# A change to a kernel

A Trainium2 kernel in Tile. Each change is traced through the code before it is run; then its result is given, and at the end why.

## The inputs

From the reference program:

~~~python
D_MODEL = 1024
BATCH = 1
SEQ = 1024
DEPTH = 1
DEC_BATCH = 1
DEC_SEQ = 32
PAST_LEN = 128
CHUNK = 64
N_PAST_CHUNKS = 8
ATT_HEADS = 8
ATT_HEAD_DIM = 64
ATT_WIDTH = ATT_HEADS * ATT_HEAD_DIM
MAX_REL = 256
REL_SIZE = MAX_REL + CHUNK
M_HEADS = 4
M_HEAD_DIM = 128
M_WIDTH = M_HEADS * M_HEAD_DIM
CONV_W = 4
D_FF = -(-8 * D_MODEL // (3 * 256)) * 256
IN_WIDTH = 3 * ATT_WIDTH + 4 * M_WIDTH + 2 * M_HEADS + 2 * D_MODEL
EPS = 1e-6
NEG = -1e30
kernel_name = 'hybrid_stream_bandattn_mlstm_step'
_drawn_inputs = setup_inputs
def setup_inputs(seed: int = 0) -> dict:
    key = jax.random.key(seed)
    ks = jax.random.split(key, 32)
    f32 = jnp.float32
    D = D_MODEL
    def nrm(k, shape, scale):
        return jax.random.normal(k, shape, f32) * scale
    pc = min(N_PAST_CHUNKS * CHUNK, PAST_LEN)
    b_if = jnp.concatenate([
        nrm(ks[14], (DEPTH, M_HEADS), 0.1),
        jnp.linspace(3.0, 6.0, M_HEADS, dtype=f32)[None, :] + nrm(ks[15], (DEPTH, M_HEADS), 0.1),
    ], axis=-1)
    return {
        'x_prompt': nrm(ks[0], (BATCH, SEQ, D), 1.0),
        'x_sample': nrm(ks[1], (DEC_BATCH, DEC_SEQ, D), 1.0),
        'cache_k': nrm(ks[2], (DEPTH, DEC_BATCH, pc, ATT_HEADS, ATT_HEAD_DIM), 1.0),
        'cache_v': nrm(ks[3], (DEPTH, DEC_BATCH, pc, ATT_HEADS, ATT_HEAD_DIM), 1.0),
        'state_conv': nrm(ks[4], (DEPTH, DEC_BATCH, CONV_W - 1, 2 * M_WIDTH), 1.0),
        'state_C': nrm(ks[5], (DEPTH, DEC_BATCH, M_HEADS, M_HEAD_DIM, M_HEAD_DIM), 1.0),
        'state_n': nrm(ks[6], (DEPTH, DEC_BATCH, M_HEADS, M_HEAD_DIM), 1.0),
        'state_m': nrm(ks[7], (DEPTH, DEC_BATCH, M_HEADS), 1.0),
        'c_prompt': nrm(ks[8], (BATCH, D), 1.0),
        'c_sample': nrm(ks[9], (DEC_BATCH, D), 1.0),
        'w_ada': nrm(ks[10], (DEPTH, D, 6 * D), 0.5 * D ** -0.5),
        'b_ada': nrm(ks[11], (DEPTH, 6 * D), 0.02),
        'g_mix': 1.0 + nrm(ks[12], (DEPTH, D), 0.02),
        'w_in': nrm(ks[13], (DEPTH, D, IN_WIDTH), D ** -0.5),
        'b_if': b_if,
        'conv_w': nrm(ks[16], (DEPTH, CONV_W, 2 * M_WIDTH), CONV_W ** -0.5),
        'conv_b': nrm(ks[17], (DEPTH, 2 * M_WIDTH), 0.02),
        'rel_bias': nrm(ks[18], (DEPTH, ATT_HEADS, REL_SIZE), 0.5),
        'mh_gain': 1.0 + nrm(ks[19], (DEPTH, M_WIDTH), 0.02),
        'w_br_att': nrm(ks[20], (DEPTH, ATT_WIDTH, D), ATT_WIDTH ** -0.5),
        'w_br_mlstm': nrm(ks[21], (DEPTH, M_WIDTH, D), M_WIDTH ** -0.5),
        'w_out': nrm(ks[22], (DEPTH, D, D), D ** -0.5),
        'g_ffn': 1.0 + nrm(ks[23], (DEPTH, D), 0.02),
        'w_gate_up': nrm(ks[24], (DEPTH, D, 2 * D_FF), D ** -0.5),
        'w_down': nrm(ks[25], (DEPTH, D_FF, D), D_FF ** -0.5),
        'g_final': 1.0 + nrm(ks[26], (D,), 0.02),
    }
def setup_inputs(seed=0):
    import zlib
    import numpy as np
    out = dict(_drawn_inputs(seed))
    spreads = {}
    factors = {'cache_k': 3.1, 'rel_bias': 4.908, 'mh_gain': 28.668, 'g_ffn': 8.0, 'g_final': 7.47}
    for name, (base, spread) in spreads.items():
        noise = np.random.default_rng([zlib.crc32(name.encode()), seed]).standard_normal(out[name].shape)
        drawn = base * np.exp(spread * noise) if base else spread * noise
        out[name] = jnp.asarray(drawn.astype(out[name].dtype))
    for name, factor in factors.items():
        out[name] = (out[name] * factor).astype(out[name].dtype)
    return out
~~~

## The kernel

This version passes the check below. Parts that the changes do not touch are left out, as marked.

~~~python
from contextlib import ExitStack
import concourse.bass as bass
import concourse.tile as tile
from concourse import mybir
from concourse.masks import make_identity
from concourse._compat import with_exitstack
F32 = mybir.dt.float32
F32R = mybir.dt.float32r
BF16 = mybir.dt.bfloat16
AF = mybir.ActivationFunctionType
ALU = mybir.AluOpType
ENG = mybir.EngineType
PSUM = bass.MemoryType.PSUM
DRAM = bass.MemoryType.DRAM
P = 128
D = 1024
S = 1024
TS = 32
T = S + TS
NT = 352
TILES = [(0, NT), (NT, 2 * NT), (2 * NT, 3 * NT)]
KD = D // P
H = 8
DH = 64
# ... lines 25 to 27 left out
EPS = 1e-6
# ... lines 29 to 31 left out
NB = 9
NC = NB * MH
QA, KA, VA, QM, KM, VM, OM, GT, GA, GM = 0, 512, 1024, 1536, 2048, 2560, 3072, 3584, 3592, 4616
R_ADA, R_GMIX, R_GFFN, R_GAIN, R_CW, R_CB, R_C = 0, 48, 56, 64, 68, 100, 108
PASSES = ((0, 0), (1, 0), (0, 1))
ROWS = ((slice(0, DH), slice(DH, P)), (slice(DH, P), slice(0, DH)))
def col_segments(lo, hi):
    out = []
    if lo < S:
        out.append((0, lo, min(hi, S)))
    if hi > S:
        out.append((1, max(lo, S), hi))
    return out
class Weights:
    def __init__(self):
        self.blocks = []
        self.loaded = self.split_n = self.done = 0
        self.ahead = 2
# ... lines 50 to 52 left out
    def advance(self):
        blocks = self.blocks
        n = len(blocks)
        while self.done < n and blocks[self.done][2] == 0:
            self.done += 1
        while True:
            room = self.split_n < min(n, self.done + self.ahead) and self.split_n < self.loaded - (self.loaded < n)
            if room and blocks[self.split_n] is self.hold:
                return
            if room and sum(x[4] for x in blocks[self.done:self.split_n + 1]) <= 4:
                x = blocks[self.split_n]
                x[3] = x[1](x[3])
                self.split_n += 1
            elif self.loaded < min(n, self.split_n + 3):
                x = blocks[self.loaded]
                x[3] = x[0]()
                self.loaded += 1
            else:
                return
    def load(self, n):
        while self.loaded < n:
            x = self.blocks[self.loaded]
            x[3] = x[0]()
            self.loaded += 1
    def use(self, w):
        self.advance()
        assert any(w is x for x in self.blocks[self.done:self.split_n])
# ... lines 80 to 82 left out
class Side:
# ... lines 84 to 97 left out
    def tick(self):
        for job in list(self.jobs):
            job[2] += job[1]
            while job[2] >= 1.0 and job in self.jobs:
                job[2] -= 1.0
                self.step(job)
    def drain(self, job):
        while job in self.jobs:
            self.step(job)
    def flush(self, n=1 << 30):
        while self.later and n:
            self.later.pop(0)()
            n -= 1
@with_exitstack
# ... lines 112 to 118 stand in the diff
    dbg=None,
):
# ... lines 121 to 128 stand in the diff
    wraw = ctx.enter_context(tc.tile_pool(name="wraw", bufs=3))
    wsp = ctx.enter_context(tc.tile_pool(name="wsp", bufs=4))
    tmp = ctx.enter_context(tc.tile_pool(name="tmp", bufs=4))
    dr = ctx.enter_context(tc.tile_pool(name="scratch", bufs=1, space=DRAM))
# ... lines 133 to 139 left out
    def nm(s):
        uid[0] += 1
        return f"{s}_{uid[0]}"
    def slot(shape, dt=F32):
        return slots.tile(shape, dt, tag="s", name=nm("s"))
    def tmpt(shape=(P, T), dt=F32):
        return tmp.tile(list(shape), dt, tag="t", name=nm("t"))
    def mmt():
        return mm.tile([P, 512], F32, tag="mm", name=nm("mm"))
    def ps_s():
        return ps.tile([P, 1024], F32, tag="S", name=nm("psS"))
    def ps_t():
        return ps.tile([P, 1024], F32, tag="PT", name=nm("psT"))
    def ps_v():
        return ps.tile([P, 512], F32, tag="pv", name=nm("psV"))
    def f(ap):
        return ap.bitcast(F32)
    side = Side()
    W = Weights()
    ident = cp.tile([P, P], F32, name="ident")
    make_identity(nc, ident)
    ones = cp.tile([P, 2], F32, name="ones")
# ... lines 162 to 183 stand in the diff
        at, i = base, 0
        while i < len(widths):
            pt = mmt()
            o, start = 0, at
            while i < len(widths) and o + widths[i] <= 512:
                n = widths[i]
                pe.transpose(pt[:, o:o + n], col[:n, i:i + 1].to_broadcast([n, P]), ident[:n, :n])
                o += n
# ... lines 192 to 324 stand in the diff
        act.activation(dst[:, 0], src, AF.Copy)
        eng.tensor_tensor(dst[:, 1], src, f(dst[:, 0]), op=ALU.subtract)
    def weight(parts, nk, uses=3, home=None):
        def load():
            raw = wraw.tile([P, KD, P], F32, tag="wraw", name=nm("wraw"))
            k = 0
            for src in parts:
                n = src.shape[0] // P
                sp.dma_start(raw[:, k:k + n], src.rearrange("(k p) c -> p k c", p=P))
                k += n
            return raw
        def split(raw):
            if home is slots:
                t = slot([P, 2, KD, P], F32R)
# ... lines 339 to 345 left out
        return [load, split, uses, None, 0 if home is slots else -(-nk // 4)]
    def unit(w, w0, xt, lo, hi, last=True):
        wt = W.use(w)
        pt = mmt()
        n = len(xt)
        for k in range(n):
            for q, (a, b) in enumerate(PASSES):
                pe.matmul(pt[:, :hi - lo], wt[(w0 + k) // 4][:, a, (w0 + k) % 4], xt[k][:, b, lo:hi],
                          start=(k == 0 and q == 0), stop=(k == n - 1 and q == 2))
            if k % 2 == 0 and k:
                side.flush(1)
            if k % 2 == 1:
                side.tick()
        if last:
# ... lines 360 to 428 stand in the diff
    ap_ = att_cm.__enter__()
    ya_d = dr.tile([4, P, T], F32, name="ya_d")
    rb_d = dr.tile([H, P, FLEN], F32, name="rb_d")
    g_d = dr.tile([16, P, T], F32, name="g_d")
    m_d = dr.tile([NC, P], F32, name="m_d")
    def w_cols(c0, home=None):
        return weight([w_in[:, c0:c0 + P]], KD, 3, home)
    plan = []
    att_q, att_k, att_v, vst_t, kf_t, vf_t = {}, {}, {}, {}, {}, {}
    def k_block(hp):
        w = w_cols(KA + hp * P)
        def run():
            kt = att_k[hp] = slot([P, 2, T], F32R)
            kf = ap_.tile([P, T - 512], F32, tag="kf", name=nm("kf"), bufs=1)
            for lo, hi, pt in units(w):
# ... lines 444 to 454 left out
        run.w = w
        return run
    def sample_tail(src, out, hp):
        pt = mmt()
# ... lines 459 to 467 left out
    def v_block(hp):
        w = w_cols(VA + hp * P)
        def run():
# ... lines 471 to 480 left out
        run.w = w
        return run
    def split_heads(dst, src, eng=None):
        hi, lo = (dst[:, :, :, 0], dst[:, :, :, 1]) if len(dst.shape) == 5 else (dst[:, :, 0], dst[:, :, 1])
# ... lines 485 to 488 left out
        dve.tensor_tensor(lo, src, f(hi), op=ALU.subtract)
# ... lines 490 to 492 left out
        pt = mmt()
# ... lines 494 to 499 left out
    def v_sample(hp, vf):
        vst = vst_t[hp] = ap_.tile([TS, 2, 2, DH], F32R, tag="vst", name=nm("vst"))
        stg = sample_tail(vf[:, S:T], new_v_s, hp)
        split_heads(vst, stg.rearrange("p (h d) -> p h d", h=2), dve)
    def low_queries(hp, lo, hi):
        for hh, (u, v) in enumerate(ROWS):
            dve.tensor_tensor(q_low[0][u, hh, lo:hi], q_raw[hp][u, lo:hi], f(att_q[hp][u, hh, lo:hi]), op=ALU.subtract)
    def q_block(hp):
        w = w_cols(QA + hp * P, None if hp else slots)
        def run():
            qt = att_q[hp] = slot([P, 2, T], F32R)
            raw = q_raw[hp] = tmpt()
            if hp == 0:
                ada_load(0)
                ql = slot([P, 2, T], F32R)
# ... lines 515 to 522 stand in the diff
                for hh, (u, v) in enumerate(ROWS):
                    pool.tensor_scalar(qt[v, hh, lo:hi], f(qt[u, hh, lo:hi]), 1.0, 1.0, op0=ALU.mult, op1=ALU.mult)
                if hp == 0:
                    low_queries(hp, lo, hi)
        run.w = w
        return run
    def gate_block(g, j):
        w = w_cols((GA, GM)[g] + j * P)
        def run():
            raw = tmpt()
            for lo, hi in TILES:
                pt = unit(w, 0, hs, lo, hi)
                act.activation(raw[:, lo:hi], pt, AF.Copy)
            sp.dma_start(g_d[2 * j + g], raw)
        run.w = w
        return run
    ckv_t = []
# ... lines 540 to 547 left out
    def cache_kv(ckv):
        t = slot([P, 2, 2, 512], F32R)
        cv = t[:, 0].rearrange("p s c -> p (s c)").rearrange("p (h s d) -> p h s d", s=2, d=DH)
        ck = t[:, 1].rearrange("p s (g t) -> p s g t", g=4)
        k4 = ckv[:, 0].rearrange("p (g t) -> p g t", g=4)
        for hh, (u, v) in enumerate(ROWS):
            act.activation(ck[u, hh], k4[u], AF.Copy)
        for hh, (u, v) in enumerate(ROWS):
            dve.tensor_tensor(ck[v, hh], k4[u], f(ck[u, hh]), op=ALU.subtract)
        split_heads(cv, ckv[:, 1].rearrange("p (h d) -> p h d", d=DH), dve)
        ckv_t.extend([ck, cv])
    def rel_bias_tile(h):
        bt = ap_.tile([P, WIN], F32, tag="bias", name=nm("bias"))
        base = rb_d[h]
        sp.dma_start(bt, bass.AP(base.tensor, base.offset + 127, [[FLEN - 1, P], [1, WIN]]))
        pool.memset(bt[0:64, 576:640], -BIG)
# ... lines 564 to 571 stand in the diff
        yield
        yaT = tmpt()
        bts = {}
        yps = {}
        def scores(it):
# ... lines 577 to 581 left out
            st = ap_.tile([P, WIN], F32, tag="st", name=nm("st"), bufs=3)
            mx = ap_.tile([P, 4], F32, tag="mx", name=nm("mx"), bufs=4)
            if qi < 8:
# ... lines 585 to 588 left out
                for o, a, b in parts:
                    for i, x in enumerate((qt, ql)):
                        pe.matmul(sc[:, o:o + b - a], x[:, hh, q0:q0 + P], kt[:, hh, k0 + a:k0 + b],
                                  start=(i == 0), stop=(i == 1))
                so, bi, sv = st[:, :w], bt[:, WIN - w:], sc[:, :w]
                if len(parts) == 2:
                    so = so.rearrange("p (a b) -> p a b", a=2)
# ... lines 596 to 602 stand in the diff
                so, bi, sv = st[:n, :w], bt[:n, 384:384 + w], sc[:n, :w]
            dve.tensor_tensor_reduce(so, sv, bi, -1.0, 3.0e38, ALU.add, ALU.min, mx[:n, 1:2])
            act.activation(st[:n, :w], st[:n, :w], AF.Exp, bias=mx[:n, 1:2], scale=-1.0, accum_out=mx[:n, 2:3])
# ... lines 606 to 609 left out
        def transposed(st, n, w):
            pT = ps_t()
            pv = ap_.tile([P, 2, WIN], F32R, tag="pT", name=nm("pT"))
            if n == P:
                for b in range(w // P):
                    pe.transpose(pT[:, b * P:(b + 1) * P], st[:, b * P:(b + 1) * P], ident)
                cuts = [(P, 0, w)]
            else:
                pe.transpose(pT[:, :TS], st[:TS, :P], ident[:TS, :TS])
                pe.transpose(pT[:TS, TS:2 * TS], st[:TS, P:w], ident[:TS, :TS])
                cuts = [(P, 0, TS), (TS, TS, 2 * TS)]
            for m, a, b in cuts:
                act.activation(pv[:m, 0, a:b], pT[:m, a:b], AF.Copy)
            return pT, pv, cuts
        def low_part(pT, pv, cuts):
            for m, a, b in cuts:
# ... lines 626 to 631 stand in the diff
            yp = yps[0]
            if qi < 8:
                i, c, a = 2, P, (qi - 1) * P
                kb0 = max(0, qi * P - 512) // P
                yo = yp[:, (qi % 2) * 256:(qi % 2 + 1) * 256]
                terms = [(vt[:, kb0 + b, hh], pv[:, :, b * P:(b + 1) * P]) for b in range(w // P)]
            else:
                i, c, a = 1, TS, S
                yo = yp[:, :2 * TS]
                terms = [(cv[:, 2 * hp + hh], pv[:, :, :TS]), (vst[:, hh], pv[:TS, :, TS:2 * TS])]
            for b, (v, p) in enumerate(terms):
# ... lines 643 to 695 left out
    def vm_block(pr):
        wd = 256 + (8 if pr == 0 else 0)
        def load():
            raw = slot([P, KD, 264])
            sp.dma_start(raw[:, :, :256],
                         w_in[:, VM + pr * 256:VM + (pr + 1) * 256].rearrange("(k p) c -> p k c", p=P))
            if pr == 0:
                sp.dma_start(raw[:, :, 256:264], w_in[:, GT:GT + 8].rearrange("(k p) c -> p k c", p=P))
            return raw
# ... lines 705 to 713 left out
        def run():
# ... lines 715 to 737 left out
        run.w = w
# ... lines 739 to 747 left out
        act.activation(z, z, AF.Exp, scale=-1.0)
# ... lines 749 to 771 left out
        pt = mmt()
# ... lines 773 to 783 left out
        pt = mmt()
# ... lines 785 to 795 left out
        pt = mmt()
# ... lines 797 to 815 left out
        pt = mmt()
# ... lines 817 to 822 left out
        act.activation(WI, M, AF.Exp, bias=mcol[:, 0:1], scale=-1.0)
        yield
        dve.tensor_tensor(EN, M, bT, op=ALU.add)
        act.activation(EN, EN, AF.Exp, scale=-1.0)
        act.activation(WS, cT, AF.Exp, bias=mcol[:, 1:2])
# ... lines 828 to 834 left out
        pt = mmt()
# ... lines 836 to 855 left out
        run.w = w
# ... lines 857 to 908 left out
            Wt = mp.tile([P, 2, P], F32, tag="W", name=nm("W"), bufs=3)
# ... lines 910 to 955 left out
            sq = mp.tile([P, P], F32, tag="sq", name=nm("sq"))
# ... lines 957 to 995 left out
        return gp.tile([P, 512], F32, tag="wa", name=nm("wa"), bufs=2)
# ... lines 997 to 1003 left out
        junk = gp.tile([P, 512], BF16, tag="junk", name="junk", bufs=1)
        sums = gp.tile([P, 2, 4, 2, KD], F32, tag="sums", name="sums", bufs=1)
        for half in range(2):
# ... lines 1007 to 1023 left out
        bias = cols[:, r0:r0 + 4 * KD].rearrange("p (v j) -> p v j", v=4)
# ... lines 1025 to 1039 left out
        run.w = w
        return run
    def branch_operands():
# ... lines 1043 to 1054 left out
        for b in range(4):
            raw = tmpt()
# ... lines 1057 to 1067 left out
    gates = [(g, j) for j in range(KD) for g in range(2)]
# ... lines 1069 to 1091 left out
    segs = [
# ... lines 1093 to 1103 left out
    for _, blocks, _, _ in segs:
        for run in blocks:
            W.add(run.w)
    class Seven:
        def __init__(self, src):
            self.s = {}
            raw = {}
            def load(c):
                raw[c] = wraw.tile([P, KD, P], F32, tag="wraw", name=nm("wraw"))
                sp.dma_start(raw[c], src(c).rearrange("(k p) c -> p k c", p=P))
# ... lines 1114 to 1144 left out
    class Fifteen:
# ... lines 1146 to 1169 left out
        def load(self, i):
            if i == 3:
                self.raw[i] = hk_pool[0].tile([P, 4, P], F32, tag="spare", name=nm("spare"))
                return
            if i == 2 and hk_pool:
                raw = hk_pool[0].tile([P, KD, P], F32, tag="raw", name=nm("raw"))
            else:
                raw = wraw.tile([P, KD, P], F32, tag="wraw", name=nm("wraw"))
            self.raw[i] = raw
            sp.dma_start(raw, self.rows[i].rearrange("(k p) c -> p k c", p=P))
# ... lines 1180 to 1200 left out
    def last_blocks(src):
        raw = []
        def load():
            raw.append(wraw.tile([P, KD, P], F32, tag="wraw", name=nm("wraw")))
            sp.dma_start(raw[0], src.rearrange("(k p) c -> p k c", p=P))
# ... lines 1206 to 1227 left out
    KP = NF - NSEVEN * KD
# ... lines 1229 to 1233 left out
    for w in w_merge + w_o[0] + w_o[1] + [w for ws in w_f for w in ws]:
        W.add(w)
    for x in fifteen:
        for w in x.blocks:
            W.add(w)
    for w in w_last[0] + w_last[1] + w_d0:
        W.add(w)
    prev = None
    for x in seven_d[0] + seven_d[1]:
        for i, w in enumerate(x.blocks[:6]):
            W.add(w)
            if i == 3 and prev:
                W.add(prev.blocks[6])
        prev = x
# ... lines 1248 to 1264 stand in the diff
        job = None
        if i == 1:
            ada = side.start(ada_rest(), ADA_STEPS, 495)
        if gen is not None:
            ticks = sum(4 * run.w[2] for run in blocks)
            delay = 13 if i >= 5 else 0
            job = side.start(gen(), steps, ticks - delay - 4, delay)
        for run in blocks:
            run()
# ... lines 1274 to 1280 left out
    def x2_tile(dt=F32):
        return x2p.tile([P, 2, T], dt, tag="x2", name=nm("x2"), bufs=4)
    xq = [x2_tile() for _ in range(4)]
    x2 = [xq[j % 4][:, j // 4] for j in range(KD)]
# ... lines 1285 to 1290 left out
    open_sl()
    merged = []
    for j in range(KD):
# ... lines 1294 to 1300 stand in the diff
            act.activation(ga[:, lo:hi], ga[:, lo:hi], AF.Sigmoid)
            pm = unit(w_merge[j], 4, ym, lo, hi, False)
            dve.tensor_tensor(gm[:, lo:hi], pm, gm[:, lo:hi], op=ALU.mult)
            pa = unit(w_merge[j], 0, ya, lo, hi)
# ... lines 1305 to 1308 left out
    ss, rb2 = tmpt(), tmpt()
    sq_last = {}
    h2 = []
    def third_tile():
        return sl_pool[0].tile([P, NT], F32, tag="sl", name=nm("sl"))
    def statistics(lo, hi):
        subs = [(a, min(a + P, hi)) for a in range(lo, hi, P)]
        pt = ps_v()
        rs = sl_pool[0].tile([P, 2, 4], F32, tag="rs", name=nm("rs"), bufs=2)
        dve.memset(rs[:, 0], 1.0)
        sq = sq_last[lo]
# ... lines 1320 to 1331 left out
        for i, (lo, hi) in enumerate(tiles):
# ... lines 1333 to 1370 left out
    def pipelined(items):
        last = []
        for sums, dst, src in items:
# ... lines 1374 to 1377 left out
        for _ in range(2):
            last.append((None, None))
            yield from parts_of(last)
    def parts_of(last):
        if last[-2:-1] and last[-2][0] is not None:
            dst, src = last[-2]
            act.activation(dst[:, 0], src, AF.Copy)
        if last[-3:-2] and last[-3][0] is not None:
            dst, src = last[-3]
# ... lines 1387 to 1389 left out
    late = {}
# ... lines 1391 to 1444 left out
        lo, hi = t
# ... lines 1446 to 1450 left out
        lo, hi = t
# ... lines 1452 to 1454 left out
    for pi, tiles in enumerate(parts):
        if pi == 1:
            job = side.start(second_norm(parts[0]), 15, 50)
        for j in range(KD):
            for lo, hi in tiles:
# ... lines 1460 to 1465 left out
                else:
                    sq = third_tile()
# ... lines 1468 to 1480 left out
    W.ahead = 4
# ... lines 1482 to 1489 left out
    for fb in range(2, NPLAIN):
        at = tmpt()
# ... lines 1492 to 1526 left out
        first = set()
# ... lines 1528 to 1574 left out
        for _ in range(2):
# ... lines 1576 to 1580 left out
        a0 = Act(fb, g0)
# ... lines 1582 to 1592 left out
    x2 = [xq[j % 4][:, j // 4] for j in range(KD)]
    cut = TILES[2][0]
    BEFORE = 12
    FIRST = BEFORE + 3 * KD
# ... lines 1597 to 1616 left out
        def subtract(dst, x, y, at=work_at):
# ... lines 1618 to 1644 left out
        at = FIRST + 28
# ... lines 1646 to 1669 left out
    def beside(units=2):
        through[0] += 1
        run_steps(units)
    at = tmpt()
    for c in range(2):
        a0, a1, d = w_last[c]
        outs = []
        acc = bank()
        times(a0, FORMS[8], acc, stop=False)
# ... lines 1679 to 1683 left out
        times(a0, FORMS[11], acc, stop=False)
# ... lines 1685 to 1692 left out
        last = third_tile()
        act.activation(last, x, AF.Copy)
        dve.tensor_tensor(last, last, y, op=ALU.subtract)
# ... lines 1696 to 1703 left out
    for _ in range(3):
# ... lines 1705 to 1720 left out
    def seven_down(x, g, c1, c2, prev):
        b, o = iter(x.blocks), operands[g]
        c11, c12, c21, c22 = (c[:, thirds[i]] for c in (c1, c2) for i in range(2))
        def product(name, acc=None):
            acc = times(next(b), o[name], bank() if acc is None else acc, onto=acc is not None)
            beside(1 + through[0] % 2)
            return acc
# ... lines 1728 to 1742 left out
    last = None
    for g in range(NSEVEN):
        for j in range(4):
            last = seven_down(seven_d[g][j], g, cs[j], cs[j + 4], last)
    last()
    class Finish:
# ... lines 1749 to 1765 left out
        def scale(self):
# ... lines 1767 to 1780 left out
    class End:
# ... lines 1782 to 1787 left out
        def take(self, j0, j1, part):
            for i, (a, b) in enumerate(self.cuts):
# ... lines 1790 to 1793 left out
                act.activation(self.ys[i][:n, j0 * P:j1 * P], py[:n, (j0 - 4 * h) * P:(j1 - 4 * h) * P], AF.Square,
                               scale=D ** -0.5, accum_out=self.st[:n, part, i:i + 1])
        def ahead(self):
# ... lines 1797 to 1803 left out
        def last(self):
# ... lines 1805 to 1817 left out
    def finish_some(ranges):
# ... lines 1819 to 1822 left out
        last = None
        for a, b in ranges:
# ... lines 1825 to 1829 left out
            last = x
# ... lines 1831 to 1835 left out
    for j in range(KD):
        if j == KD - 1:
            side.drain(job)
            end = End()
        acc = bank()
        for w, (k0, k1) in zip(w_d1[j], chunks):
            wt = W.use(w)
            for k in range(k0, k1):
                while steps and (min(k + 4, NF - 1), 2) not in piece_of:
                    steps.pop(0)[2]()
                for q, (u, v) in enumerate(PASSES):
# ... lines 1847 to 1850 left out
            W.used(w)
            if j == KD - 1 and k0 == 0:
                end.ahead()
        while steps:
            steps.pop(0)[2]()
        for c, a, b in col_segments(cut, T):
            dve.scalar_tensor_tensor(x2[j][:, a:b], acc[:, a - cut:b - cut], gt2[:, c, j:j + 1], x2[j][:, a:b],
                                     op0=ALU.mult, op1=ALU.add)
    end.last()
    close_sl()
# ... lines 1861 to 1867 stand in the diff
_OUTS = [(1, S, D), (1, TS, D), (4, P, 512), _V, (P, 3, KD), (1, 1, MH, P, P), (1, 1, MH, P), (1, 1, MH),
         (4, P, TS), (1, 1, TS, H, DH), (P, 3, KD), (1, 1, MH, P, P), (1, 1, MH, P), (1, 1, MH)]
def kernel(**inputs):
    import numpy as _np
# ... lines 1872 to 1877 left out
    for name in _INS:
        if name == "params":
            a = _np.concatenate([_np.asarray(inputs[n]).reshape(-1, P) for n in _PARAMS]).T
        elif name == "c_rows":
# ... lines 1882 to 1891 stand in the diff
            a = a.reshape(P, 4, P).transpose(2, 1, 0).reshape(P, 512)
        if name == "state_conv":
            a = a.reshape(24, P).T
        a = _np.ascontiguousarray(a)
        arrays[f"in_{name}_dram"] = a
        args.append(nc.dram_tensor(f"in_{name}_dram", a.shape, _mybir.dt.from_np(a.dtype), kind="ExternalInput").ap())
    for i, shape in enumerate(_OUTS):
        args.append(nc.dram_tensor(f"out_{i}_dram", shape, F32, kind="ExternalOutput").ap())
# ... lines 1900 to 1903 left out
    for i in (2, 8):
        outs[i] = _np.ascontiguousarray(outs[i].transpose(2, 0, 1)).reshape(1, 1, -1, H, DH)
# ... lines 1906 to 1908 left out
~~~

## The check

Each version is built for the chip and then run in the instruction-level simulator with its race detector on. The run must end, and the outputs must be finite and agree with the reference within bounds. A version can fail by a data race, a semaphore race, a deadlock, NaN or inf, wrong values, a read of memory that it has not written, or a refusal by the build. The simulator fills memory that was never written with NaN and refuses most reads of bytes that still belong to an earlier tile. Tile gives a tile its slot at its first write; tiles of one tag take their slots in the order in which the code first writes them, while other ready work may be reordered; a deadlock over slots is found when the kernel is built.

## Change 1, to the kernel above

~~~diff
--- before.py
+++ after.py
@@ -112,7 +112,7 @@
 def hybrid_stream_step(
     ctx: ExitStack,
     tc: tile.TileContext,
-    x_prompt, x_sample, cache_k, cache_v, state_conv, state_C, state_n, state_m,
+    x_t, cache_k, cache_v, state_conv, state_C, state_n, state_m,
     params, c_rows, w_ada, w_mod, w_in, b_if, rel_row, w_br_att, w_br_mlstm, w_out, w_gate_up, w_down, g_final,
     y_prompt, y_sample, new_k_p, new_v_p, new_conv_p, new_C_p, new_n_p, new_m_p,
     new_k_s, new_v_s, new_conv_s, new_C_s, new_n_s, new_m_s,
@@ -121,8 +121,7 @@
     nc = tc.nc
     dbg = dbg or {}
     pe, act, dve, pool, sp = nc.tensor, nc.scalar, nc.vector, nc.gpsimd, nc.sync
-    xp, xs_in = x_prompt[0], x_sample[0]
-    w_in, w_ada, w_out, w_down = w_in[0], w_ada[0], w_out[0], w_down[0]
+    w_in, w_out, w_down = w_in[0], w_out[0], w_down[0]
     w_bra, w_brm, w_gu = w_br_att[0], w_br_mlstm[0], w_gate_up[0]
     cp = ctx.enter_context(tc.tile_pool(name="const", bufs=1))
     slots = ctx.enter_context(tc.tile_pool(name="slots", bufs=16))
@@ -162,22 +161,12 @@
     pool.memset(ones, 1.0)
     mhalf = cp.tile([P, 16], F32, name="mhalf")
     pool.memset(mhalf, -0.5)
-    ssq = cp.tile([P, NB], F32, name="ssq")
-    pool.memset(ssq, 1.0)
+    roots = cp.tile([P, 2, NB], F32, name="roots")
+    pool.memset(roots, 1.0)
     NR = R_C + 16
     cols = cp.tile([P, NR], F32, name="cols")
-    xtok = []
-    for i in range(KD):
-        if i % 2 == 0:
-            xt = slot([P, 2, D])
-            xtok += [xt[:, 0], xt[:, 1]]
-        sp.dma_start(xtok[i], xp[i * P:(i + 1) * P])
-    pool.dma_start(cols, params)
-    xsm = tmpt((TS, D))
-    sp.dma_start(xsm, xs_in)
+    act.dma_start(cols, params)
     csil = cp.tile([P, KD, 2], F32, name="csil")
-    def param_cols():
-        act.activation(csil, cols[:, R_C:R_C + 16].rearrange("p (c k) -> p k c", c=2), AF.Silu)
     def bc2(ap):
         return ap.unsqueeze(1).to_broadcast([P, 2, KD])
     def bcast_cols(dst, col, widths, base):
@@ -192,133 +181,103 @@
                 i += 1
             act.activation(dst[:, start:start + o], pt[:, :o], AF.Copy)
             at += o
-    rstd = cp.tile([P, NB], F32, name="rstd")
     xres = dr.tile([KD, P, T], F32, name="xres")
-    xTs, xTp, xns = [], [], []
+    xTp = [slot([P, 2, T]) for _ in range(KD // 2)]
+    xTs = [xTp[j // 2][:, j % 2] for j in range(KD)]
+    CUT = TILES[2][0]
     for j in range(KD):
-        if j % 2 == 0:
-            xT2 = slot([P, 2, T])
-            xTp.append(xT2)
-        xTs.append(xT2[:, j % 2])
+        sp.dma_start(xTs[j][:, :CUT], x_t[j][:, :CUT])
+    first_cols = (KA, VA, QA)
+    first_ws = [wraw.tile([P, KD, P], F32, tag="wraw", name=nm("wraw")) for _ in first_cols]
     was = []
-    first_ws, first_cols = [], (KA, VA)
-    def load_ada(n):
-        while len(was) < n:
-            wa = slot([P, 2048])
-            sp.dma_start(wa, w_ada[len(was) * P:(len(was) + 1) * P, 0:2048])
-            was.append(wa)
-    load_ada(KD)
-    def square_sum(i):
-        n = P if i < 8 else TS
-        src = xtok[i] if i < 8 else xsm
-        junk = tmpt((P, D), BF16)
-        dve.tensor_tensor_reduce(junk[:n], src, src, 1.0, 0.0, ALU.mult, ALU.add, ssq[:n, i:i + 1])
-    def x_transposes(g, j):
-        pt = mmt()
-        for n in range(2):
-            for i in range(2):
-                at = (2 * n + i) * P
-                pe.transpose(pt[:, at:at + P], xtok[2 * g + i][:, (j + n) * P:(j + n + 1) * P], ident)
-        act.activation(xTp[j // 2][:, :, g * 256:(g + 1) * 256], pt.rearrange("p (n t) -> p n t", n=2), AF.Copy)
-    for g in range(4):
+    def load_ada():
+        j = len(was)
+        wa = slot([P, 2, D])
         for i in range(2):
-            square_sum(2 * g + i)
-        for j in range(0, KD, 2):
-            x_transposes(g, j)
-        if g == 2:
-            param_cols()
-    square_sum(8)
-    for j0 in range(0, KD, 4):
-        pt = mmt()
-        for j in range(j0, j0 + 4):
-            pe.transpose(pt[:, (j - j0) * TS:(j - j0 + 1) * TS], xsm[:, j * P:(j + 1) * P], ident[:TS, :TS])
-        for j in range(j0, j0 + 4):
-            act.activation(xTs[j][:, S:T], pt[:, (j - j0) * TS:(j - j0 + 1) * TS], AF.Copy)
-    pool.tensor_scalar(ssq, ssq, 1.0 / D, EPS, op0=ALU.mult, op1=ALU.add)
-    pool.tensor_tensor(rstd, ssq, mhalf[:, :NB], op=ALU.pow)
+            sp.dma_start(wa[:, i], w_ada[i, j])
+        was.append(wa)
+    def load_first(half):
+        for raw, c in zip(first_ws, first_cols):
+            sp.dma_start(raw[:, 4 * half:4 * half + 4], w_in[512 * half:512 * half + 512, c:c + P].rearrange(
+                "(k p) c -> p k c", p=P))
+    crow = slot([P, 2, D])
+    load_ada()
+    load_first(0)
+    load_ada()
+    for i, xp in enumerate(xTp):
+        sp.dma_start(xp[:, :, CUT:], x_t[2 * i:2 * i + 2].rearrange("n p t -> p n t")[:, :, CUT:])
+    load_ada()
+    load_first(1)
+    for _ in range(3, KD):
+        load_ada()
     RB = tmpt()
-    psH, psA = ps_v(), ps_t()
-    acv = [tmpt((P, D)) for _ in range(2)]
-    sum_at = [psH, psA[:, 512:]]
-    def shift_part(k, c, a, b):
-        o, w, x = acv[c][:, a * P:b * P], was[k][:, a * P:b * P], csil[:, k, c:c + 1]
-        if k == 0:
-            dve.tensor_scalar(o, w, x, None, op0=ALU.mult)
-        else:
-            dve.scalar_tensor_tensor(o, w, x, o, op0=ALU.mult, op1=ALU.add)
-    def first_ada():
-        first_load()
-        for k in range(KD):
-            for b in range(KD):
-                out = psA[:, b * P:(b + 1) * P]
-                c = csil[:, k].unsqueeze(1).to_broadcast([P, DH, 2])
-                pe.matmul(out.rearrange("p (r c) -> p r c", c=2), was[k][:, D + b * P:D + (b + 1) * P], c,
-                          start=(k == 0 and b % 4 == 0), stop=(k == KD - 1), skip_group_check=True)
-            if k < KD - 1:
-                for c in range(2):
-                    shift_part(k, c, 0, KD)
-            else:
-                shift_part(k, 0, 0, 2)
-                shift_part(k, 1, 0, 2)
-                shift_part(k, 0, 2, KD)
-            if k == 0:
-                bcast_cols(RB, rstd, [P] * 8 + [TS], 0)
-    def first_load():
-        for _ in range(2):
-            first_ws.append(wraw.tile([P, KD, P], F32, tag="wraw", name=nm("wraw")))
-        for half in range(2):
-            for raw, c in zip(first_ws, first_cols):
-                sp.dma_start(raw[:, 4 * half:4 * half + 4], w_in[512 * half:512 * half + 512, c:c + P].rearrange(
-                    "(k p) c -> p k c", p=P))
-        W.loaded = 2
-        W.load(3)
-    def row_sums(c, a, b):
-        for b in range(a, b):
-            at = (b % 4) * P + c * DH
-            pe.matmul(sum_at[b // 4][:, at:at + DH], acv[c][:, b * P:(b + 1) * P],
-                      ones[:, 0:1].to_broadcast([P, DH]), start=(c == 0 and b % 4 == 0), stop=True,
-                      skip_group_check=True)
-            if c == 1 and b >= 2:
-                pe.matmul(sum_at[b // 4][:, at:at + DH], was[KD - 1][:, b * P:(b + 1) * P],
-                          csil[:, KD - 1, 1:2].to_broadcast([P, DH]), start=False, stop=True, skip_group_check=True)
+    junk = tmpt((P, D), BF16)
+    gb1 = cp.tile([P, KD], F32, name="gb1")
+    sha = cp.tile([P, 2, KD], F32, name="sha")
     sh1 = cp.tile([P, 2, KD], F32, name="sh1")
     s1 = cp.tile([P, 2, KD], F32, name="s1")
-    def first_shift(a, b):
-        p3 = sum_at[a // 4].rearrange("p (b c r) -> p c b r", c=2, r=DH)[:, :, a % 4:a % 4 + b - a, 0]
-        dve.tensor_tensor(sh1[:, :, a:b], p3, cols[:, R_ADA + a:R_ADA + b].unsqueeze(1).to_broadcast([P, 2, b - a]),
-                          op=ALU.add)
-    def first_scale():
-        p3 = psA.rearrange("p (b r) -> p r b", r=P)[:, 0:2]
-        dve.tensor_tensor(s1, p3, bc2(cols[:, R_ADA + 8:R_ADA + 16]), op=ALU.add)
-        dve.scalar_tensor_tensor(s1, s1, 1.0, bc2(cols[:, R_GMIX:R_GMIX + 8]), op0=ALU.add, op1=ALU.mult)
+    gm1 = cols[:, R_GMIX:R_GMIX + KD]
+    psA, psH = ps_t(), ps_v()
+    tok = psA[:, 512:]
+    def conditioning():
+        act.activation(csil, cols[:, R_C:R_C + 16].rearrange("p (c k) -> p k c", c=2), AF.Silu)
+        for c in range(2):
+            for h in range(2):
+                pt = mmt()
+                for i in range(4):
+                    k = R_C + 8 * c + 4 * h + i
+                    pe.transpose(pt[:, i * P:(i + 1) * P], cols[:, k:k + 1].to_broadcast([P, P]), ident)
+                act.activation(crow[:, c, h * 512:(h + 1) * 512], pt, AF.Silu)
+        dve.scalar_tensor_tensor(gb1, cols[:, R_ADA + 8:R_ADA + 16], 1.0, gm1, op0=ALU.add, op1=ALU.mult)
+    sq = {}
+    def square(j, lo, hi):
+        sq[j] = tmpt()
+        act.activation(sq[j][:, :hi - lo], xTs[j][:, lo:hi], AF.Square)
+    def add_squares(i, j, n):
+        dve.tensor_tensor(sq[i][:, :n], sq[i][:, :n], sq[j][:, :n], op=ALU.add)
+    def subs(lo, hi):
+        return [(a, min(a + P, hi)) for a in range(lo, hi, P)]
+    def token_sums(j, tiles, begin, end):
+        col = 0
+        for lo, hi in tiles:
+            for a, b in subs(lo, hi):
+                a0 = tiles[0][0]
+                pe.matmul(tok[:b - a, col:col + 1], sq[j][:, a - a0:b - a0], ones[:, 0:1],
+                          start=(begin and col == 0), stop=end, skip_group_check=True)
+                col += 1
+    def token_roots(t, col):
+        n = TILES[t][1] - TILES[t][0] - 2 * P
+        r = roots[:, :, 3 * t:3 * t + 3]
+        dve.tensor_scalar(r[:, 0, :2], tok[:, col:col + 2], 1.0 / D, EPS, op0=ALU.mult, op1=ALU.add)
+        dve.tensor_scalar(r[:n, 0, 2:], tok[:n, col + 2:col + 3], 1.0 / D, EPS, op0=ALU.mult, op1=ALU.add)
+        pool.tensor_tensor(r[:, 1], r[:, 0], mhalf[:, :3], op=ALU.pow)
+    def scale_sums(j, i=0):
+        at = 2 * (KD * i + j)
+        for k in range(KD):
+            pe.matmul(psH[:, at:at + 2], was[j][:, i, k * P:(k + 1) * P], csil[:, k], start=(k == 0), stop=(k == KD - 1),
+                      skip_group_check=True)
+    def scale_done(j):
+        act.activation(s1[:, :, j], psH[:, 2 * j:2 * j + 2], AF.Identity, scale=gm1[:, j:j + 1], bias=gb1[:, j:j + 1])
+    def shift_sums(j, c):
+        dve.tensor_tensor_reduce(junk, was[j][:, 1], crow[:, c], 1.0, 0.0, ALU.mult, ALU.add, sha[:, c, j:j + 1])
+    def shift_done(j, c):
+        act.activation(sh1[:, c, j:j + 1], sha[:, c, j:j + 1], AF.Identity, bias=cols[:, R_ADA + j:R_ADA + j + 1])
     hs = []
-    def scaled_x(j, lo=0, hi=T):
-        if j % 2 == 0 and lo == 0:
-            xn2 = slot([P, 2, T])
-            xns.extend([xn2[:, 0], xn2[:, 1]])
-        for c, a, b in col_segments(lo, hi):
-            dve.scalar_tensor_tensor(xns[j][:, a:b], xTs[j][:, a:b], s1[:, c, j:j + 1], RB[:, a:b], op0=ALU.mult,
-                                     op1=ALU.mult)
-    def high_h(j, lo=0, hi=T):
+    def scaled_x(j, lo, hi):
+        x = xTs[j][:, lo:hi]
+        dve.tensor_tensor(x, x, RB[:, lo:hi], op=ALU.mult)
+    def high_h(j, lo, hi):
         if lo == 0:
             hs.append(slot([P, 2, T], F32R))
         for c, a, b in col_segments(lo, hi):
-            x = xns[j][:, a:b]
-            if c == 1:
-                act.activation(x, x, AF.Identity, bias=sh1[:, c, j:j + 1])
-            act.activation(hs[j][:, 0, a:b], x, AF.Identity, bias=sh1[:, c, j:j + 1] if c == 0 else 0.0)
-    def low_h(j, lo=0, hi=T):
+            act.activation(hs[j][:, 0, a:b], xTs[j][:, a:b], AF.Identity, scale=s1[:, c, j:j + 1],
+                           bias=sh1[:, c, j:j + 1])
+    def whole_h(j, lo, hi):
         for c, a, b in col_segments(lo, hi):
-            x, o, h = xns[j][:, a:b], hs[j][:, 1, a:b], f(hs[j][:, 0, a:b])
-            if c == 0:
-                dve.scalar_tensor_tensor(o, x, sh1[:, c, j:j + 1], h, op0=ALU.add, op1=ALU.subtract)
-            else:
-                pool.tensor_tensor(o, x, h, op=ALU.subtract)
-    def first_h(j):
-        for lo, hi in TILES if j == 1 else [(0, T)]:
-            high_h(j, lo, hi)
-        scaled_x(j + 1) if j + 1 < KD else None
-        low_h(j)
+            x = xTs[j][:, a:b]
+            act.activation(x, x, AF.Identity, scale=s1[:, c, j:j + 1], bias=sh1[:, c, j:j + 1])
+    def low_h(j, lo, hi):
+        dve.tensor_tensor(hs[j][:, 1, lo:hi], xTs[j][:, lo:hi], f(hs[j][:, 0, lo:hi]), op=ALU.subtract)
     def wsplit_tile():
         return wsp.tile([P, 2, 4, P], F32R, tag="wsp", name=nm("wsp"))
     def split_to(dst, src, eng=dve):
@@ -360,69 +319,119 @@
             W.used(w)
         return pt[:, :hi - lo]
     first = {}
-    def first_split(half):
-        for w in W.blocks[:2]:
-            if half == 0:
+    def first_high(i, half):
+        w, raw = W.blocks[i], first_ws[i]
+        if half == 0:
+            if i < 2:
                 w[3] = [wsplit_tile(), wsplit_tile()]
-        for w, raw in zip(W.blocks, first_ws):
-            act.activation(w[3][half][:, 0], raw[:, 4 * half:4 * half + 4], AF.Copy)
+            else:
+                t = slot([P, 2, KD, P], F32R)
+                w[3] = [t[:, :, :4], t[:, :, 4:]]
+        act.activation(w[3][half][:, 0], raw[:, 4 * half:4 * half + 4], AF.Copy)
     def first_low(i, half):
         hi, lo = (W.blocks[i][3][half][:, x] for x in (0, 1))
         dve.tensor_tensor(lo, first_ws[i][:, 4 * half:4 * half + 4], f(hi), op=ALU.subtract)
-    def first_units(ws):
+    def first_units():
+        early, late = TILES[:2], TILES[2]
+        conditioning()
+        for j in range(KD):
+            square(j, 0, CUT)
+            if j % 2:
+                add_squares(j - 1, j, CUT)
+                token_sums(j - 1, early, j == 1, j == KD - 1)
+        scale_sums(0)
+        scale_sums(0, 1)
+        first_high(0, 0)
+        for t, (lo, hi) in enumerate(early):
+            token_roots(t, 3 * t)
+            bcast_cols(RB, roots[:, 1, 3 * t:3 * t + 3], [b - a for a, b in subs(lo, hi)], lo)
+        scale_done(0)
+        for c in range(2):
+            at = 2 * KD + c
+            act.activation(sh1[:, c, 0:1], psH[:, at:at + 1], AF.Identity, bias=cols[:, R_ADA:R_ADA + 1])
         S = ps_s()
-        pts = [[mmt() for _ in TILES], [S[:, :512], S[:, 512:], psA[:, :512]]]
-        wts = [w[3] for w in ws]
+        pts = [[S[:, :512], S[:, 512:]], [psA[:, :512], mmt()], [mmt(), mmt()], ]
+        last = [tok, psH]
         def product(k, i, q, t):
             (a, b), (lo, hi) = PASSES[q], TILES[t]
-            pe.matmul(pts[i][t][:, :hi - lo], wts[i][k // 4][:, a, k % 4], hs[k][:, b, lo:hi],
+            out = last[i] if t == 2 else pts[i][t]
+            pe.matmul(out[:, :hi - lo], W.blocks[i][3][k // 4][:, a, k % 4], hs[k][:, b, lo:hi],
                       start=(k == 0 and q == 0), stop=(k == KD - 1 and q == 2))
-        for t, (lo, hi) in enumerate(TILES):
+        for t, (lo, hi) in enumerate(early):
             scaled_x(0, lo, hi)
-            if t == 0:
-                first_shift(0, 2)
             high_h(0, lo, hi)
-            for i in range(2):
-                product(0, i, 0, t)
-            row_sums(0, t + 5, t + 6)
-        for i in range(2):
+            first_high(t + 1, 0)
+        whole_h(0, 0, CUT)
+        for i in range(3):
             first_low(i, 0)
-            for t in range(3):
-                product(0, i, 1, t)
-        row_sums(1, 4, KD)
-        for lo, hi in TILES:
-            low_h(0, lo, hi)
-        for lo, hi in TILES:
-            scaled_x(1, lo, hi)
-        for i in range(2):
-            for t in range(3):
-                product(0, i, 2, t)
-        for k in range(1, KD):
-            first_h(k)
-            if k == 1:
-                first_shift(2, 4)
-                first_shift(4, KD)
-                W.split_n = 2
-                W.ahead = 3
+        def late_squares(j0, j1):
+            for j in range(j0, j1, 2):
+                for i in range(2):
+                    square(j + i, *late)
+                add_squares(j, j + 1, NT)
+            add_squares(j0, j0 + 2, NT)
+            token_sums(j0, [late], j0 == 0, j1 == KD)
+        def late_h(j):
+            scaled_x(j, *late)
+            high_h(j, *late)
+            whole_h(j, *late)
+            low_h(j, *late)
+        for k in range(KD):
+            n = k + 1
+            for i in range(3):
+                for t in range(2):
+                    product(k, i, 0, t)
+            if n < KD:
+                scale_sums(n)
+                shift_sums(n, 0)
+                scaled_x(n, 0, CUT)
+                scale_done(n)
+                shift_done(n, 0)
+                high_h(n, 0, CUT)
+                whole_h(n, 0, CUT)
+            low_h(k, 0, CUT)
+            for i in range(3):
+                for t in range(2):
+                    product(k, i, 1, t)
             if k in (1, 2):
-                if k == 1:
-                    first_split(1)
+                late_squares(4 * k - 4, 4 * k)
+            if k == 3:
+                token_roots(2, 0)
+                at = 0
+                for i, (a, b) in enumerate(subs(*late)):
+                    pe.transpose(tok[:, 64 + at:64 + at + b - a], roots[:b - a, 1, 6 + i:7 + i].to_broadcast([b - a, P]),
+                                 ident[:b - a, :b - a])
+                    at += b - a
+                act.activation(RB[:, late[0]:late[1]], tok[:, 64:64 + at], AF.Copy)
+            if 1 <= k <= 3:
+                first_high(k - 1, 1)
                 first_low(k - 1, 1)
-            if k == 6:
-                W.advance()
-            order = [(i, q, t) for i in range(2) for q in range(3) for t in range(3)]
-            if k == KD - 1:
-                order.sort(key=lambda x: (x[0], x[2]))
-            for x in order:
-                product(k, *x)
-        for w, pt in zip(ws, pts):
-            first[id(w)] = [p[:, :hi - lo] for p, (lo, hi) in zip(pt, TILES)]
-            for _ in TILES:
+            if n < KD:
+                shift_sums(n, 1)
+                shift_done(n, 1)
+            if k >= 4:
+                late_h(k - 4)
+            for i in range(3):
+                for t in range(2):
+                    product(k, i, 2, t)
+            if k == 5:
+                W.loaded = W.split_n = 3
+                W.load(6)
+        for j in range(4, KD):
+            late_h(j)
+        for k in range(KD):
+            for q in range(3):
+                for i in range(2):
+                    product(k, i, q, 2)
+        for i, w in enumerate(W.blocks[:3]):
+            first[id(w)] = [p[:, :NT] for p in (pts[i] + last[i:i + 1])]
+            for _ in first[id(w)]:
                 W.used(w)
+        W.advance()
     def units(w):
         done = first.get(id(w))
         for t, (lo, hi) in enumerate(TILES):
-            yield lo, hi, done[t] if done else unit(w, 0, hs, lo, hi)
+            yield lo, hi, done[t] if done and t < len(done) else unit(w, 0, hs, lo, hi)
     gp_cm = tc.tile_pool(name="gates", bufs=1)
     gp = gp_cm.__enter__()
     att_cm = tc.tile_pool(name="att", bufs=2)
@@ -515,8 +524,7 @@
                 for hh, (u, v) in enumerate(ROWS):
                     pool.memset(f(ql[v, hh]), 0.0)
                 q_low.append(ql)
-            for lo, hi in TILES:
-                pt = unit(w, 0, hs, lo, hi)
+            for lo, hi, pt in units(w):
                 act.activation(raw[:, lo:hi], pt, AF.Copy, scale=DH ** -0.5)
                 for hh, (u, v) in enumerate(ROWS):
                     act.activation(qt[u, hh, lo:hi], pt[u], AF.Copy, scale=DH ** -0.5)
@@ -564,8 +572,7 @@
         pool.memset(bt[64:128, 0:64], -BIG)
         return bt
     def attention(hp):
-        ck, cv = ckv_t
-        kt, qt, vt, vst = att_k[hp], att_q[hp], att_v[hp], vst_t[hp]
+        kt, qt = att_k[hp], att_q[hp]
         ql = q_low[0]
         if hp:
             low_queries(hp, 0, T)
@@ -596,7 +603,7 @@
                     bi = bi.rearrange("p (a b) -> p a b", a=2)
                     sv = sc.rearrange("p (a b) -> p a b", a=2)[:, :, :w // 2]
             else:
-                n, w = TS, P + TS
+                n, w, ck = TS, P + TS, ckv_t[0]
                 for o, b, keys in ((0, P, ck[:, hh, hp]), (P, w, kt[:, hh, S:T])):
                     for i, x in enumerate((qt, ql)):
                         pe.matmul(sc[:TS, o:b], x[:, hh, S:T], keys, start=(i == 0), stop=(i == 1))
@@ -626,6 +633,7 @@
                 dve.tensor_tensor(pv[:m, 1, a:b], pT[:m, a:b], f(pv[:m, 0, a:b]), op=ALU.subtract)
         def values(it, pv, w):
             hh, qi = it
+            vt, vst, cv = att_v[hp], vst_t[hp], ckv_t[1]
             hd = slice(hh * DH, (hh + 1) * DH)
             if qi % 2 == 0:
                 yps[0] = ps_v()
@@ -1248,17 +1256,7 @@
     W.add(prev.blocks[6])
     for w in [w for ws in w_d1 for w in ws]:
         W.add(w)
-    first_ada()
-    first_split(0)
-    row_sums(0, 0, 2)
-    row_sums(1, 0, 2)
-    row_sums(0, 2, 4)
-    row_sums(1, 2, 4)
-    first_scale()
-    row_sums(0, 4, 5)
-    for j in range(KD):
-        sp.dma_start(xres[j], xTs[j])
-    first_units([run.w for run in segs[0][1][:2]])
+    first_units()
     W.ahead = 2
     for i, (before, blocks, gen, steps) in enumerate(segs):
         before()
@@ -1294,7 +1292,7 @@
         ga, gm = tmpt(), tmpt()
         sp.dma_start(ga, g_d[2 * j])
         sp.dma_start(gm, g_d[2 * j + 1])
-        sp.dma_start(x2[j], xres[j])
+        sp.dma_start(x2[j], x_t[j])
         mg = slot([P, 2, T], F32R)
         for lo, hi in TILES:
             act.activation(gm[:, lo:hi], gm[:, lo:hi], AF.Sigmoid)
@@ -1861,7 +1859,7 @@
     pb_cm.__exit__(None, None, None)
     mm_cm.__exit__(None, None, None)
 _PARAMS = ["b_ada", "g_mix", "g_ffn", "mh_gain", "conv_w", "conv_b", "c_prompt", "c_sample"]
-_INS = ["x_prompt", "x_sample", "cache_k", "cache_v", "state_conv", "state_C", "state_n", "state_m",
+_INS = ["x", "cache_k", "cache_v", "state_conv", "state_C", "state_n", "state_m",
         "params", "c_rows", "w_ada", "w_mod", "w_in", "b_if", "rel_bias",
         "w_br_att", "w_br_mlstm", "w_out", "w_gate_up", "w_down", "g_final"]
 _V = (1, 1, 512, H, DH)
@@ -1882,10 +1880,17 @@
             a = _np.concatenate([_np.asarray(inputs["c_prompt"]), _np.asarray(inputs["c_sample"])])
         elif name == "w_mod":
             a = _np.asarray(inputs["w_ada"])[0, :, 2 * D:].reshape(2, 512, 4 * KD, P).transpose(0, 2, 3, 1)
+        elif name == "x":
+            a = _np.concatenate([_np.asarray(inputs[n])[0] for n in ("x_prompt", "x_sample")])
+            a = a.T.reshape(KD, P, T)
+        elif name == "w_ada":
+            a = _np.asarray(inputs["w_ada"])[0, :, :2 * D].reshape(KD, P, 2, KD, P)
+            shift = a[:, :, 0].transpose(2, 3, 0, 1).copy()
+            scale = a[:, :, 1].transpose(2, 1, 0, 3)
+            shift[0] = a[:, :, 0, 0].transpose(1, 0, 2)
+            a = _np.stack([scale, shift]).reshape(2, KD, P, D)
         else:
             a = _np.asarray(inputs[name])
-        if name == "w_ada":
-            a = a[:, :, :2 * D]
         if name == "rel_bias":
             a = _np.pad(a[0][:, ::-1], ((0, 0), (383, 64)), mode="edge")
         if name == "cache_k":
~~~

### Trace

1. Hunks in order.
- Signature and `w_ada`: one input `x_t`; `w_ada` is no longer indexed by layer.
- Setup: `roots [P,2,9]` replaces `ssq`/`rstd`; `cols` arrives on the ACT queue; four `xTp` slots are filled by DMA; three `first_ws`; eight `was [P,2,D]`; `crow`; new helpers.
- `first_units`: PSUM tiles `S`, `psA`/`tok`, `psH`, three `mmt`; tags "s", "t", "wraw", "wsp".
- `q_block` goes through `units`.
- `attention`: `vt`, `vst`, `ck`, `cv` are looked up later.
- The old start sequence and the `xres` stores go; `x2[j]` loads `x_t[j]`.
- Host: new `x` and `w_ada` layouts.

2. Do the host layouts match the reads? `a.T.reshape(KD, P, T)` gives feature block, feature, token, which is what `x_t[j][:, :CUT]` takes. `scale = a[:, :, 1].transpose(2, 1, 0, 3)` is (block, p, k, c), so `was[j][:, 0, k*P:(k+1)*P]` is the stationary block for contraction chunk k. `shift` is (block, c, k, p): a row per output feature with all 1024 inputs along the free dim. `shift[0]` is overwritten with (p, k, c), the matmul form, and block 0 alone uses `scale_sums(0, 1)`; `shift_sums` runs for n = 1..7. The two forms agree.

3. Is `crow` in the same input order? Transposing `cols[:, k:k+1].to_broadcast([P, P])` with k = R_C + 8c + 4h + i puts chunk 4h+i in every partition at h*512 + i*128. That equals k*128 + p of the shift row. `_PARAMS` ends with c_prompt, then c_sample, so c = 0, 1 match. `scale_done` computes g*sum + (b+1)*g, the old formula.

4. Token sums. The early tiles give subs 128, 128, 96 twice: six columns of `tok`. `start=(begin and col == 0)` clears the bank on all four quadrants once, since col 0 spans 128 partitions; columns 1..5 then find clear bits and overwrite, and later calls add. This is the Trainium skill's PSUM idiom of `first_mm` on the first matmul of a bank only, with disjoint columns. Pairs (0,1)...(6,7) are each summed once. `token_roots` reads 96 rows of the third column; rows 96..127 of `roots` hold 1.0 from the memset, so the pow over 128 rows reads written bytes. The late sums restart in columns 0..2 at k=1 and end at k=2. The transposes at k=3 use columns 64..415, within 512.

5. Does a `start` destroy an open partial sum? `scale_sums(j)` restarts the `psH` bank per j, but each group finishes its eight matmuls first, and the skill says the clear affects bits, not data, so columns 0:2 and 16:18 stay readable. The products at t=2 take `tok` and `psH` only after the k loop. `psA[:, :512]` accumulates across the loop while `tok` restarts, but that is the other bank. The open product groups during the loop sit in S (two), `psA` low, and three `mmt`: six separate banks.

6. Three `mmt` were live together before as well (`[mmt() for _ in TILES]`), so three exist. Inside the k loop nothing else calls `mmt`. Afterwards K sits in S and `tok`, V in `psA`, one `mmt`, `psH`, and Q in two `mmt`. Could `sample_tail` want a fourth before V is emptied? Lines 444 to 454 are left out. Even if it is called directly, the copies out of V's bank do not, in the printed lines, depend on it; they are ready work, and their completion returns the bank.

7. Tag "s", 16 slots, by first write: four `xTp`, eight `was`, `crow` (13), `hs[0]` (14), Q weights (15, `first_high(2, 0)`), `hs[1]` (16). `hs[2]` at k=1 needs a release: `was[0]` ended with `scale_sums(0, 1)`. At k=2 `hs[3]` takes `was[1]`, last read by `shift_sums(1, 1)` in k=0. At k=6 `hs[7]` can take `was[5]`. No cycle forms.

8. Tag "t", 4 slots. The early squares hold at most four. Then RB, then `junk` at k=0. At k=1 `late_squares(0, 4)` writes sq0 and sq1; the add frees sq1; sq2 takes it; sq3 now finds RB, `junk`, sq0 and sq2 live. Is that a deadlock? sq0 and sq2 need sq3 first, and RB lasts to `late_h(7)`. `junk` ends with `shift_sums(7, 1)`, written at k=6. Those reduces read only `was[n][:, 1]` and `crow`. All eight `was` already have slots and are loaded by SP DMAs with no wait; `sha` columns differ.

9. So, unless a left-out line fixes VectorE's order, all fourteen reduces are ready work that may run ahead on VectorE while the blocked square waits, and none needs a product or a late square. `junk` is then freed and sq3 gets its slot. At k=2 RB plus sq4, sq6, sq7 make four. The squeeze resolves, but only by reordering; it is the tightest spot of the change.

10. Order inside the data. `square` on the early part precedes `scaled_x`. `high_h` reads the scaled x, then `whole_h` overwrites it in place, then `low_h` subtracts: each a tracked dependency. Late columns 704..1055 are squared at k=1, 2, RB is filled there at k=3, and `late_h(0)` starts at k=4. `late_h` needs `sh1[:, 1, j]`: j=0 is written before the loop, n=1..7 by `shift_done(n, 1)` at k=n-1, before `late_h(n)` at k=n+4 or after the loop.

11. Weights. `first_high(k - 1, 1)` at k=1..3 fills the second halves before k=4 reads `[k // 4]` = 1. The first halves of low parts come before the loop. `W.load(6)` at k=5 follows the last read of `first_ws` at k=3, so three wraw slots come free. Blocks 0 and 1 get three `used` calls; block 2 gets two, and the third tile runs in `unit`, whose `W.use` finds done=2 and split_n at least 3. That block 2 is the Q block rests on segs, left out; its `home` of slots fits the code's branch for i = 2.

12. Legality. GpSimd touches only SBUF (`roots`, `mhalf`); PSUM readers are ACT and DVE with one PSUM operand; the matmuls have N of 1, 2 or 352. `xres` is left without a reader in the printed lines, and `x2[j]` reads an input, so nothing unwritten is fetched. In `attention` the lookups move to later calls, reading the same lists; other uses in lines 643 to 695 are left out. Const growth is about 100 bytes, with no total available.

13. Weighing: no fault survives the trace. The riskiest new access is the fifth "t" tile of step 8, closed by `shift_sums(n, 1)` depending only on `was` and `crow`, so a deadlock refusal is the residual risk, followed by something in the unseen `k_block` lines. The forecast is a pass.

Verdict before the run: it passes the check (chance of passing: 77 in 100).

### Result

The version deadlocked.

~~~text
DeadlockException: Deadlock detected!
Tile wraw_59_570 (needed by I-571, InstDMACopy from kernel.py::292) is waiting for a slot of tag 'wraw' of pool 'wraw' (bufs=3); all of that tag's slots are held by wraw_5_107, wraw_6_108, wraw_7_109.
Tile t_50_372 (needed by I-373, InstActivation from kernel.py::235) is waiting for a slot of tag 't' of pool 'tmp' (bufs=4); all of that tag's slots are held by t_17_145, t_18_146, t_47_365, t_49_370.
Tile wa_148_1216 (needed by I-1217, InstDMACopy from kernel.py::1010) is waiting for a slot of tag 'wa' of pool 'gates' (bufs=2); all of that tag's slots are held by wa_122_1067, wa_72_751.
Tile bias_246_1849 (needed by I-1850, InstDMACopy from kernel.py::570) is waiting for a slot of tag 'bias' of pool 'att' (bufs=2); all of that tag's slots are held by bias_159_1285, bias_88_877.
If the tiles on a line above must be live at the same time, raise bufs= for their tag or give some of them another tag.
  line 1905, in kernel: with _tile.TileContext(nc) as tc:
~~~

## Trying a fix

The 't' line is the fault of steps 8 and 9. `t_50_372` is sq3 of `late_squares(0, 4)` at k=1. Its four slots are held by `RB` (`t_17_145`), `junk` (`t_18_146`), sq0 (`t_47_365`) and sq2 (`t_49_370`). The reordering that was to free `junk` early did not happen.

~~~diff
--- before.py
+++ after.py
@@ -212,5 +212,4 @@
         load_ada()
     RB = tmpt()
-    junk = tmpt((P, D), BF16)
     gb1 = cp.tile([P, KD], F32, name="gb1")
     sha = cp.tile([P, 2, KD], F32, name="sha")
@@ -260,5 +259,5 @@
         act.activation(s1[:, :, j], psH[:, 2 * j:2 * j + 2], AF.Identity, scale=gm1[:, j:j + 1], bias=gb1[:, j:j + 1])
     def shift_sums(j, c):
-        dve.tensor_tensor_reduce(junk, was[j][:, 1], crow[:, c], 1.0, 0.0, ALU.mult, ALU.add, sha[:, c, j:j + 1])
+        dve.tensor_tensor_reduce(was[j][:, 0], was[j][:, 1], crow[:, c], 1.0, 0.0, ALU.mult, ALU.add, sha[:, c, j:j + 1])
     def shift_done(j, c):
         act.activation(sh1[:, c, j:j + 1], sha[:, c, j:j + 1], AF.Identity, bias=cols[:, R_ADA + j:R_ADA + j + 1])
~~~

The unused products go into `was[j][:, 0]`, whose last read, `scale_sums(j)`, is written before both reduces. That leaves `RB`, sq0, sq2 and sq3: four tiles for four slots, with no added space. The `was` lifetimes keep their ends. The wraw, wa and bias waits should clear as later work proceeds. The remaining risk is a hidden wait for a fourth `mmt` tile in the left-out lines of `k_block`. Chance of passing: 73 in 100.

The patched version passed the check.

The run confirms that four live `t` tiles fit and that the feared `mmt` wait does not stop the build; it was not made on a chip. The holder names in the cause follow from the counter in `nm`: the four `xTp` take 1 to 4, `first_ws` 5 to 7 (the wraw holders in the message), `crow` and `was` 8 to 16, `RB` 17 and `junk` 18; counting on in code order gives 47 to 50 to sq0 to sq3. The patch cures the fault, at k = 2 too, where `junk` was also live. It gives up one overlap: each `shift_sums(j, c)` now waits for `scale_sums(j)` to finish reading `was[j][:, 0]`.

## Why change 1 failed

Tiles of one tag are first written in code order, so a tag's demand must fit `bufs` in that order unless a release is sure to come first. `tmp` has `bufs=4`, and the last write of `junk`, `shift_sums(7, 1)` at k = 6, stands after the late squares. Before the change there were no late squares, and no scratch output of `tmp` lived across calls: `square_sum` took a fresh `junk` per call, dead after its one reduce. Why the build did not run the later reduces first is not printed.

On a chip. The build stops while the instructions are being ordered, so no program exists and nothing reaches a chip.

The trace in hindsight. Step 8 counted the five tiles correctly. Step 9 then dismissed the count with "all fourteen reduces are ready work that may run ahead on VectorE", and step 13 closed on it. That other ready work may be reordered was taken as a promise that the builder would run reduces from k = 6 to free a slot for k = 1. In code order, only three of the fourteen precede the late squares of k = 1: (1, 0), (1, 1) and (2, 0), so eleven remained.

Step 9's second count, "RB plus sq4, sq6, sq7 make four", leaves out `junk`, which in code order is still live at k = 2; that is five again. In the patched version both counts are four.

Step 11's release of the `wraw` slots depends on passing this point, which the build of the failing version never did.

To carry over. When a change adds tiles to a tag or lengthens their lives, count the live tiles at each first write in code order, scratch outputs that nobody reads included. Where a count above `bufs` is saved only by later instructions running ahead, the build may still deadlock.
